# A change to a kernel

A Trainium2 kernel in Tile for eight cores. Each change is traced through the code before it is run; then its result is given, and at the end why.

## The inputs

From the reference program:

~~~python
D_MODEL = 1024
BATCH = 1
SEQ = 512
DEPTH = 1
GLA_HEADS = 4
GLA_QK = D_MODEL // 2
GLA_V = D_MODEL
GLA_DK = GLA_QK // GLA_HEADS
GLA_DV = GLA_V // GLA_HEADS
GLA_LOWRANK = 16
GLA_LOGIT_NORM = 16.0
HGRN_EXPAND = 128
HGRN_HEADS = D_MODEL // HGRN_EXPAND
HGRN_K = D_MODEL
HGRN_V = D_MODEL
HGRN_DV = HGRN_V // HGRN_HEADS
D_FF = ((8 * D_MODEL // 3 + 255) // 256) * 256
CONV_W = 3
CHUNK = 64
EPS = 1e-6
IN_SIZES = (GLA_QK, GLA_QK, GLA_V, GLA_V, GLA_LOWRANK,
            HGRN_K, HGRN_K, HGRN_V, HGRN_V, D_MODEL, D_MODEL)
D_IN = sum(IN_SIZES)
kernel_name = "hybrid_gla_hgrn2_convffn_adaln"
_drawn_inputs = setup_float32
def setup_float32(seed: int = 0) -> dict:
    key = jax.random.key(0)
    ks = jax.random.split(key, 20)
    def nrm(k, shape, scale):
        return jax.random.normal(k, shape, jnp.float32) * scale
    return {
        "x": nrm(ks[0], (BATCH, SEQ, D_MODEL), 1.0),
        "c": nrm(ks[1], (BATCH, D_MODEL), 1.0),
        "w_ada": nrm(ks[2], (DEPTH, D_MODEL, 6 * D_MODEL), 0.5 * D_MODEL ** -0.5),
        "b_ada": nrm(ks[3], (DEPTH, 6 * D_MODEL), 0.02),
        "norm_mix_w": 1.0 + nrm(ks[4], (DEPTH, D_MODEL), 0.02),
        "w_in": nrm(ks[5], (DEPTH, D_MODEL, D_IN), D_MODEL ** -0.5),
        "w_gk2": nrm(ks[6], (DEPTH, GLA_LOWRANK, GLA_QK), GLA_LOWRANK ** -0.5),
        "b_gk2": nrm(ks[7], (DEPTH, GLA_QK), 0.1),
        "gla_norm_w": 1.0 + nrm(ks[8], (DEPTH, GLA_DV), 0.02),
        "hgrn_lb": nrm(ks[9], (DEPTH + 1, HGRN_K), 0.1),
        "hgrn_norm_w": 1.0 + nrm(ks[10], (DEPTH, HGRN_DV), 0.02),
        "w_out": nrm(ks[11], (DEPTH, D_MODEL, D_MODEL), D_MODEL ** -0.5),
        "norm_ffn_w": 1.0 + nrm(ks[12], (DEPTH, D_MODEL), 0.02),
        "w_up": nrm(ks[13], (DEPTH, D_MODEL, 2 * D_FF), D_MODEL ** -0.5),
        "conv_w": nrm(ks[14], (DEPTH, CONV_W, 2 * D_FF), CONV_W ** -0.5),
        "conv_b": nrm(ks[15], (DEPTH, 2 * D_FF), 0.02),
        "w_down": nrm(ks[16], (DEPTH, D_FF, D_MODEL), D_FF ** -0.5),
        "final_norm_w": 1.0 + nrm(ks[17], (D_MODEL,), 0.02),
    }
def setup_float32(seed=0):
    import zlib
    import numpy as np
    out = dict(_drawn_inputs(seed))
    spreads = {}
    factors = {'b_ada': 2.736,
     'norm_mix_w': 8.0,
     'w_gk2': 2.728,
     'b_gk2': 8.0,
     'gla_norm_w': 27.145,
     'hgrn_lb': 8.0,
     'hgrn_norm_w': 22.985,
     'norm_ffn_w': 22.748,
     'conv_b': 21.99,
     'final_norm_w': 8.503}
    for name, (base, spread) in spreads.items():
        noise = np.random.default_rng([zlib.crc32(name.encode()), seed]).standard_normal(out[name].shape)
        drawn = base * np.exp(spread * noise) if base else spread * noise
        out[name] = __import__('jax').numpy.asarray(drawn.astype(out[name].dtype))
    for name, factor in factors.items():
        out[name] = (out[name] * factor).astype(out[name].dtype)
    return out
def setup_inputs():
    return {k: jnp.asarray(v).astype(jnp.bfloat16) for k, v in setup_float32(0).items()}
~~~

## The kernel

This version passes the check below.

~~~python
import numpy as np
import ml_dtypes
from concourse import mybir
import concourse.bass as bass
from concourse.alu_op_type import AluOpType as OP
BF = mybir.dt.bfloat16
F32 = mybir.dt.float32
ACT = mybir.ActivationFunctionType
AX = mybir.AxisListType
R8 = ("core_a", "core_b", "hbm")
R4 = ("core_a", "core_b")
EPS = 1e-6
OFF = dict(gq=0, gk=512, gv=1024, gg=2048, glr=3072, hq=3088, hf=4112, hi=5136, hg=6160, ma=7184, mb=8208)
def input_shard_spec():
    return {
        "c": (None, R8),
        "w_ada": (None, R8, None),
        "w_gk2": (None, None, R4),
        "b_gk2": (None, R4),
        "gla_norm_w": (None, "hbm"),
        "hgrn_lb": (None, R8),
    }
def kernel(tc, ins, outs):
    nc = tc.nc
    v, s, g, te = nc.vector, nc.scalar, nc.gpsimd, nc.tensor
    out = outs[0]
    NH, TN = 2, 256
    PC = ((0, 0, 32), (1, 0, 16), (1, 16, 16))
    pid = nc.sync.partition_id()
    ident_np = np.eye(128, dtype=np.float32).astype(ml_dtypes.bfloat16)
    pp_ = np.arange(128)[:, None] % 64
    mask_np = np.tile((np.arange(64)[None, :] >= pp_).astype(np.int16), (1, 4))
    sel_np = (np.arange(8)[:, None] // 2 == np.arange(8)[None, :] // 2).astype(np.float32) / 2
    ident_d = nc.inline_tensor(ident_np, name="c_ident")
    mask_d = nc.inline_tensor(mask_np, name="c_mask")
    sel_d = nc.inline_tensor(sel_np, name="c_sel")
    JM = ((0, 128), (1, 128), (2, 96))
    with tc.sbuf_pool(name="sb", bufs=1) as sb, tc.sbuf_pool(name="wk", bufs=1) as wk, \
            tc.psum_pool(name="ps", bufs=1) as ps, tc.manual_schedule(engines={
                mybir.EngineType.Activation, mybir.EngineType.SP, mybir.EngineType.DVE, mybir.EngineType.Pool, mybir.EngineType.PE}):
        def pj(name, shape=(128, 512), dt=F32):
            return ps.tile(list(shape), dt, name=name, tag="pj", bufs=3)
        def la(name, shape=(128, 512), dt=F32):
            return ps.tile(list(shape), dt, name=name, tag="la", bufs=2)
        def tl(name, shape, dt=F32, **kw):
            return sb.tile(list(shape), dt, name=name, **kw)
        def wt(name, shape, dt=F32, **kw):
            return wk.tile(list(shape), dt, name=name, **kw)
        c_sb = tl("c_sb", (128, 1), BF)
        c_act = tl("c_act", (128, 1), BF)
        wada = tl("wada", (128, 6144), BF, tag="wd")
        x_sb = tl("x_sb", (128, 4, 1024), BF, tag="xw")
        xo = tl("xo", (64, 1024), BF)
        xoT = tl("xoT", (128, 8, 64))
        hT = tl("hT", (128, 8, 512), BF)
        rowsA = tl("rowsA", (56, 128), BF)
        rowsB = tl("rowsB", (19, 128), BF)
        gt0 = tl("gt0", (1, 8))
        gt1 = tl("gt1", (1, 8))
        vec = tl("vec", (128, 80))
        cvr = tl("cvr", (8, 384), BF)
        cvv = tl("cvv", (128, 3, 8))
        ident = tl("ident", (128, 128), BF)
        mask = tl("mask", (128, 4, 64), mybir.dt.int16)
        rst = tl("rst", (128, 512))
        sel = tl("sel", (128, 8))
        wrow = tl("wrow", (128, 256), BF)
        one1024 = tl("one1024", (128, 128), BF)
        epsc = tl("epsc", (128, 1))
        wglr = tl("wglr", (128, 8, 32), BF)
        wgk0 = tl("wgk0", (16, 128), BF)
        wgs = tl("wgs", (128, 128), BF)
        whh = tl("whh", (128, 8, 2, 128), BF)
        wqk = tl("wqk", (128, 8, 2, 128), BF)
        wv = tl("wv", (128, 8, 2, 128), BF)
        wg = tl("wg", (128, 8, 4, 128), BF)
        wout = tl("wout", (128, 8, 1024), BF)
        wup = tl("wup", (128, 8, 2, 352), BF)
        adap = tl("adap", (128, 48))
        adag0 = tl("adag0", (128, 8, 16))
        adag1 = tl("adag1", (128, 8, 32))
        ada = tl("ada", (128, 48))
        ss = [tl(f"ss{h}", (128, 2)) for h in range(NH)]
        sx = [tl(f"sx{h}", (128, 2, 2)) for h in range(NH)]
        ssg = [tl(f"ssg{h}", (128, 8, 2)) for h in range(NH)]
        merged = [tl(f"merged{h}", (128, 8, 32), BF) for h in range(NH)]
        mg = [tl(f"mg{h}", (128, 8, 32), BF) for h in range(NH)]
        h2 = [[tl(f"h2{h}{i}", (128, 4, 32), BF) for i in range(2)] for h in range(NH)]
        H2 = [[tl(f"H2{h}{i}", (128, 8, 4, 32), BF) for i in range(2)] for h in range(NH)]
        hres = [tl(f"hres{h}", (128, 8, 32)) for h in range(NH)]
        hrs = [tl(f"hrs{h}", (128, 2, 8, 32), BF) for h in range(NH)]
        act = [[tl(f"act{p}{j}", (128, 8 * PC[p][2]), BF) for j in range(3)] for p in range(3)]
        pd = [[tl(f"pd{p}{q}", (128, 8, 4, PC[p][2]), BF) for q in range(2)] for p in range(3)]
        rv = [[tl(f"rv{p}{q}", (128, 8, 4, PC[p][2]), BF) for q in range(2)] for p in range(3)]
        fin = [tl(f"fin{h}", (128, 256), BF) for h in range(NH)]
        fin = [fin[0][:], fin[1][0:64], fin[1][64:128]]
        allt = [tl(f"allf{h}", (128, 8, 256), BF) for h in range(NH)]
        allf = [allt[0][:], allt[1][0:64], allt[1][64:128]]
        fmod = tl("fmod", (128, 8))
        gfb = tl("gfb", (128, 8), BF)
        identf = tl("identf", (128, 128))
        gfr = tl("gfr", (128, 1024), BF)
        shared = [adag0, adag1] + ssg + mg + H2[0] + H2[1] + rv[0] + rv[1] + rv[2] + allt
        with tc.collective(replica_groups=[list(range(8))], shared_outs=[t[:] for t in shared], sems=len(shared) + 4) as cc:
            semi = iter(cc.sems)
            def xchg(dst, src, **kw):
                sm = next(semi)
                n = cc.remote_dma_broadcast_einops(dst, src, remote_sem=sm, **kw)
                cc.wait_inc(sm, n, acquire=[dst])
            D = nc.sync.dma_start
            GD = nc.gpsimd.dma_start
            gate_i = [0]
            def gate(dep):
                i = gate_i[0]
                gate_i[0] += 1
                D(out=gt1[0:1, i:i + 1], in_=dep)
            D(out=c_sb[:], in_=ins["c"].rearrange("o p -> p o"))
            D(out=wada[:, 0:2048], in_=ins["w_ada"][0, :, 0:2048])
            D(out=rowsA[0:48, :], in_=ins["b_ada"][0].rearrange("(k p) -> k p", p=128))
            D(out=rowsA[48:56, :], in_=ins["norm_mix_w"][0].rearrange("(k p) -> k p", p=128))
            xr = ins["x"][0].rearrange("(a p) d -> p a d", p=128)
            for a in range(4):
                D(out=x_sb[:, a, :], in_=xr[:, a, :])
            W = ins["w_in"][0].rearrange("(k p) c -> p k c", p=128)
            GD(out=ident[:], in_=ident_d[:])
            g.memset(wglr[:], 0.0)
            GD(out=wgk0[:], in_=ins["w_gk2"][0])
            zz = tl("zz", (128, 128), BF)
            epsr = tl("epsr", (1, 128))
            oner = tl("oner", (1, 32))
            nhalf = tl("nhalf", (128, 1))
            g.memset(nhalf[:], -0.5)
            v.memset(epsr[:], EPS)
            v.memset(oner[:], 1.0)
            v.memset(cvr[:], 0.0)
            v.memset(zz[:], 0.0)
            v.memset(one1024[:], 1.0 / 1024)
            g.tensor_copy(identf[:], ident[:])
            v.memset(epsc[:], EPS)
            v.memset(wgs[:], 0.0)
            def warm(dep, n):
                pw = ps.tile([128, 512], F32, name="pw", tag="u", bufs=1)
                for _ in range(n):
                    te.matmul(pw[:], zz[:, 0:128], dep, start=True, stop=True)
            s.activation(c_act[:], c_sb[:], ACT.Silu)
            s.preload_act_table_set("natural_log_exp_and_others")
            rs = tl("rs", (128, 2, 4))
            lnx = tl("lnx", (128, 4))
            rstd = tl("rstd", (128, 4))
            pa = la("pa", (128, 16))
            for i in range(16):
                te.matmul(pa[:, i:i + 1], wada[:, i * 128:i * 128 + 128], c_act[:], start=True, stop=True)
            v.tensor_copy(adap[:, 0:16], pa[:])
            sm0 = next(semi)
            n0 = cc.remote_dma_broadcast_einops(adag0[:], adap[:, 0:16], remote_sem=sm0, repeat="R p f -> S p R f")
            g.tensor_copy(gt0[0:1, 0:1], adap[0:1, 0:1])
            GD(out=wglr[:, :, 0:16], in_=W[:, :, OFF["glr"]:OFF["glr"] + 16])
            gate(gt0[0:1, 0:1])
            cc.wait_inc(sm0, n0, acquire=[adag0[:]])
            pv = la("pv", (128, 80), BF)
            te.transpose(pv[:, 0:56], rowsA[:], ident[0:56, 0:56])
            dg = tl("dg", (128, 4, 128), BF)
            amod = tl("amod", (128, 8))
            PT = ("o", "la", "pj", "o", "la", "o", "la", "pj")
            pts = {}
            def x_sq(a):
                junk = wt("junk", (128, 1024), BF, tag="bd", bufs=2)
                s.activation(junk[:, 0:512], x_sb[:, a, 0:512], ACT.Square, accum_out=rs[:, 0, a:a + 1])
                v.scalar_tensor_tensor(junk[:, 512:1024], x_sb[:, a, 512:1024], 1.0, x_sb[:, a, 512:1024], op0=OP.mult, op1=OP.mult,
                                       accum_out=rs[:, 1, a:a + 1])
                v.tensor_tensor(rs[:, 0, a:a + 1], rs[:, 0, a:a + 1], rs[:, 1, a:a + 1], op=OP.add)
                if a < 3:
                    warm(x_sb[:, a, 0:512], 2)
            def x_rstd(a, n=1):
                s.activation(lnx[:, a:a + n], rs[:, 0, a:a + n], ACT.Ln, bias=epsc[:], scale=1.0 / 1024)
                s.activation(rstd[:, a:a + n], lnx[:, a:a + n], ACT.Exp, scale=-0.5)
            def x_dg(a):
                v.tensor_scalar(dg[:, a, :], ident[:], rstd[:, a:a + 1], None, op0=OP.mult)
            def x_pt(k, a):
                if k not in pts:
                    pts[k] = ps.tile([128, 512], F32, name="pt", tag=PT[k], bufs=dict(o=2, la=2, pj=3)[PT[k]])
                te.matmul(pts[k][:, a * 128:a * 128 + 128], x_sb[:, a, k * 128:k * 128 + 128], dg[:, a, :], start=True, stop=True)
            def x_ev(k):
                if k % 2 == 0:
                    v.tensor_scalar(hT[:, k, :], pts[k][:], amod[:, k:k + 1], ada[:, k:k + 1], op0=OP.mult, op1=OP.add)
                else:
                    s.activation(hT[:, k, :], pts[k][:], ACT.Identity, bias=ada[:, k:k + 1], scale=amod[:, k:k + 1])
            x_sq(0)
            x_sq(1)
            v.tensor_copy(vec[:, 0:56], pv[:, 0:56])
            x_rstd(0)
            x_sq(2)
            x_dg(0)
            x_sq(3)
            x_rstd(1, 2)
            x_rstd(3)
            x_dg(1)
            x_dg(2)
            v.tensor_reduce(ada[:, 0:16], adag0[:].rearrange("p r f -> p f r"), axis=AX.X, op=OP.add)
            v.tensor_tensor(ada[:, 0:16], ada[:, 0:16], vec[:, 0:16], op=OP.add)
            x_dg(3)
            v.scalar_tensor_tensor(amod[:], ada[:, 8:16], 1.0, vec[:, 48:56], op0=OP.add, op1=OP.mult)
            g.memset(rst[:], 1.0)
            g.memset(rst[:].rearrange("p (n u) -> p n u", u=64)[:, :, 0], 0.0)
            KK = [wt(f"KK{h}", (128, 2, 4, 128), BF) for h in range(NH)]
            scm = [wt(f"scm{h}", (128, 4, 128), BF) for h in range(NH)]
            for h in range(NH):
                g.memset(KK[h][:, :, :, 32:64], 0.0)
                g.memset(scm[h][:], 0.0)
            phf = pj("phf")
            phq = pj("phq")
            def hk(k, w, dst):
                te.matmul(dst[:], whh[:, k, w, :], hT[:, k, :], start=k == 0, stop=k == 7)
            for a in range(4):
                for k in range(5):
                    x_pt(k, a)
            warm(x_sb[:, 3, 0:512], 1)
            head = (pid // 2) * 128
            own = pid * 128
            cof = pid * 352
            def wl(dst, n, off):
                D(out=dst, in_=W[:, :, bass.ds(OFF[n] + off, 128)])
            wl(whh[:, :, 1, :], "hf", own)
            wl(whh[:, :, 0, :], "hq", own)
            D(out=rowsB[0:1, :], in_=ins["b_gk2"][:, :])
            D(out=rowsB[1:3, :], in_=ins["hgrn_lb"][:, :])
            D(out=rowsB[3:11, :], in_=ins["norm_ffn_w"][0].rearrange("(k p) -> k p", p=128))
            D(out=rowsB[11:19, :], in_=ins["final_norm_w"].rearrange("(k p) -> k p", p=128))
            wl(wqk[:, :, 1, :], "gk", head)
            wl(wqk[:, :, 0, :], "gq", head)
            wl(wv[:, :, 0, :], "gv", own)
            wl(wv[:, :, 1, :], "hi", own)
            for i, n in enumerate(("gg", "hg", "ma", "mb")):
                wl(wg[:, :, i, :], n, own)
            D(out=mask[:].rearrange("p a c -> p (a c)"), in_=mask_d[:])
            D(out=sel[:], in_=sel_d[bass.ds(pid, 1), :].broadcast_to([128, 8]))
            D(out=wrow[:, 0:128], in_=ins["gla_norm_w"][:, :].broadcast_to([128, 128]))
            D(out=wrow[:, 128:256], in_=ins["hgrn_norm_w"][:, :].broadcast_to([128, 128]))
            for a in range(2):
                D(out=wada[:, 2048 + a * 2048:4096 + a * 2048], in_=ins["w_ada"][0, :, 2048 + a * 2048:4096 + a * 2048])
            wdn = tl("wdn", (128, 4, 1024), BF, tag="xw")
            D(out=cvr[0:6, 0:352], in_=ins["conv_w"][0].rearrange("s (g c) -> (s g) c", g=2)[:, bass.ds(cof, 352)])
            D(out=cvr[6:8, 0:352], in_=ins["conv_b"][0].rearrange("(g c) -> g c", g=2)[:, bass.ds(cof, 352)])
            D(out=xo[0:32, :], in_=ins["x"][0, bass.ds(pid * 32, 32), :])
            for a in range(2):
                D(out=xo[32 + a * 16:48 + a * 16, :], in_=ins["x"][0, bass.ds(pid * 16 + 256 + a * 128, 16), :])
            wor = ins["w_out"][0].rearrange("(k p) d -> p k d", p=128)
            for k in range(0, 8, 2):
                D(out=wout[:, k:k + 2, :], in_=wor[:, k:k + 2, :])
            wur = ins["w_up"][0].rearrange("(k p) (g c) -> p k g c", p=128, g=2)
            def load_wup(k0, k1):
                for k in range(k0, k1, 2):
                    for gi in range(2):
                        D(out=wup[:, k:k + 2, gi, :], in_=wur[:, k:k + 2, gi, bass.ds(cof, 352)])
            load_wup(0, 2)
            for k in range(5):
                x_ev(k)
            for k in range(8):
                hk(k, 1, phf)
                if k < 3:
                    for a in range(4):
                        x_pt(k + 5, a)
                    x_ev(k + 5)
            s.preload_act_table_set("silu_and_others")
            pvb = la("pvb", (128, 20), BF)
            te.transpose(pvb[:, 0:19], rowsB[:], ident[0:19, 0:19])
            pg = la("pg")
            for k in range(8):
                jj = k % 4
                te.matmul(pg[32 * jj:32 * jj + 32, :], wglr[:, k, :], hT[:, k, :], start=k < 4, stop=k >= 4, tile_position=(0, 32 * jj))
            for k in range(8):
                hk(k, 0, phq)
            v.tensor_copy(vec[:, 72:75], pvb[:, 0:3])
            v.tensor_copy(vec[:, 56:72], pvb[:, 3:19])
            lbt = tl("lbt", (128, 6))
            v.tensor_tensor(lbt[:, 0:1], vec[:, 73:74], vec[:, 74:75], op=OP.subtract)
            s.activation(lbt[:, 1:2], lbt[:, 0:1], ACT.Tanh, scale=0.5)
            v.tensor_scalar(lbt[:, 2:3], lbt[:, 1:2], -0.25, 0.25, op0=OP.mult, op1=OP.add)
            v.tensor_scalar(lbt[:, 3:4], lbt[:, 1:2], 0.25, 0.75, op0=OP.mult, op1=OP.add)
            v.tensor_scalar(lbt[:, 4:5], lbt[:, 1:2], 0.25, -0.25, op0=OP.mult, op1=OP.add)
            bgk = tl("bgk", (128, 1))
            v.tensor_scalar(bgk[:], vec[:, 72:73], 1.0 / 16, None, op0=OP.mult)
            for j in range(4):
                v.tensor_scalar(wgs[32 * j:32 * j + 16, :], wgk0[:], 1.0 / 16, None, op0=OP.mult)
            def proj(dst, w):
                for k in range(8):
                    te.matmul(dst, w[:, k, :], hT[:, k, :], start=k == 0, stop=k == 7)
            glr = wt("glr", (128, 512), BF)
            pk = la("pk")
            th = wt("th", (128, 512))
            qs = wt("qs", (128, 512), BF)
            ab = wt("ab", (128, 512))
            mn = wt("mn", (128, 512))
            key = wt("key", (128, 512), BF)
            s.activation(th[:], phf[:], ACT.Tanh, scale=0.5)
            s.activation(qs[:], phq[:], ACT.Silu)
            s.preload_act_table_set("natural_log_exp_and_others")
            LG = wt("LG", (128, 2, 512))
            b = wt("b", (128, 2, 512))
            s.activation(LG[:, 1, :], th[:], ACT.Ln, bias=lbt[:, 3:4], scale=lbt[:, 2:3])
            v.tensor_copy(glr[:], pg[:])
            te.matmul(pk[:], wgs[:], glr[:], start=True, stop=True)
            v.tensor_scalar(key[:], th[:], lbt[:, 4:5], lbt[:, 2:3], op0=OP.mult, op1=OP.add)
            v.tensor_scalar(mn[:], pk[:], bgk[:], 0.0, op0=OP.add, op1=OP.min)
            s.activation(ab[:], pk[:], ACT.Abs, bias=bgk[:])
            s.activation(ab[:], ab[:], ACT.Exp, scale=-16.0)
            s.activation(ab[:], ab[:], ACT.Ln, bias=1.0)
            v.tensor_tensor_scan(b[:, 1, :], rst[:], LG[:, 1, :], 0.0, op0=OP.mult, op1=OP.add)
            vv = wt("vv", (128, 4, 256), BF)
            pvs = []
            def vvcp(a2):
                s.activation(vv[:, a2 * 2:a2 * 2 + 2, :], pvs[a2][:], ACT.Copy)
            pgk = ps.tile([128, 512], F32, name="pgk", tag="o", bufs=2)
            proj(pgk[:], wqk[:, :, 1, :])
            pgq = ps.tile([128, 512], F32, name="pgq", tag="o", bufs=2)
            proj(pgq[:], wqk[:, :, 0, :])
            for a2 in range(2):
                pvv = pj("pvv", (128, 2, 256))
                for a in range(2):
                    t0 = (a2 * 2 + a) * 128
                    for k in range(8):
                        te.matmul(pvv[:, a, :], hT[:, k, t0:t0 + 128], wv[:, k].rearrange("p g c -> p (g c)"), start=k == 0, stop=k == 7)
                pvs.append(pvv)
            e1 = wt("e1", (128, 2, 512), BF)
            e2 = wt("e2", (128, 2, 512), BF)
            qq = [wt(f"qq{h}", (128, 2, TN), BF) for h in range(NH)]
            kkf = [wt(f"kkf{h}", (128, 2, TN), BF) for h in range(NH)]
            qe = [wt(f"qe{h}", (128, 2, TN), BF) for h in range(NH)]
            kd = [wt(f"kd{h}", (128, 2, TN), BF) for h in range(NH)]
            ex = wt("ex", (128, 2, 48))
            sc_ = 128.0 ** -0.5
            def decay(hd):
                bh = b[:, hd, :]
                b4 = bh.rearrange("p (n u) -> p n u", u=32)
                bc = bh.rearrange("p (n u) -> p n u", u=64)
                bd = wt("bd", (128, 16, 32), bufs=2)
                v.tensor_tensor(bd[:], b4, b4[:, :, 15:16].broadcast_to([128, 16, 32]), op=OP.subtract)
                sm = wt("sm", (128, 48), bufs=2)
                g.tensor_copy(sm[:, 0:16], b4[:, :, 15])
                g.tensor_tensor(sm[:, 16:32].rearrange("p (n u) -> p n u", u=2),
                                bc[:, :, 63:64].broadcast_to([128, 8, 2]), bc[:, :, 15:48:32], op=OP.subtract)
                g.tensor_tensor(sm[:, 32:40], bc[:, :, 47], bc[:, :, 15], op=OP.subtract)
                g.tensor_copy(sm[:, 40:48], bc[:, :, 63])
                bdf = bd[:].rearrange("p n u -> p (n u)")
                s.activation(e2[:, hd, :], bdf, ACT.Exp, scale=-1.0)
                s.activation(e1[:, hd, :], bdf, ACT.Exp)
                s.activation(ex[:, hd, :], sm[:], ACT.Exp)
            def scaled_a(hd, h):
                cs = slice(h * TN, h * TN + TN)
                kh, qh, K = kkf[h][:, hd, :], qq[h][:, hd, :], KK[h]
                v.tensor_tensor(kh, (key if hd else pgk)[:, cs], e2[:, hd, cs], op=OP.mult)
                kk4 = kh.rearrange("p (n u) -> p n u", u=64)
                g.tensor_copy(K[:, hd, :, 0:32], kk4[:, :, 0:32])
                g.tensor_copy(K[:, hd, :, 96:128], kk4[:, :, 32:64])
                v.scalar_tensor_tensor(qh, (qs if hd else pgq)[:, cs], sc_, e1[:, hd, cs], op0=OP.mult, op1=OP.mult)
            def scaled_b(hd, h):
                exh = ex[:, hd, :]
                kh, qh, K = kkf[h][:, hd, :], qq[h][:, hd, :], KK[h]
                kk4 = kh.rearrange("p (n u) -> p n u", u=64)
                v.tensor_tensor(K[:, hd, :, 64:96], kk4[:, :, 0:32], exh[:, 32 + 4 * h:36 + 4 * h].unsqueeze(2).broadcast_to([128, 4, 32]), op=OP.mult)
                v.tensor_tensor(kd[h][:, hd, :].rearrange("p (n u) -> p n u", u=32), kh.rearrange("p (n u) -> p n u", u=32),
                                exh[:, 16 + 8 * h:24 + 8 * h].unsqueeze(2).broadcast_to([128, 8, 32]), op=OP.mult)
                (g if h else v).tensor_tensor(qe[h][:, hd, :].rearrange("p (n u) -> p n u", u=32), qh.rearrange("p (n u) -> p n u", u=32),
                                exh[:, 8 * h:8 * h + 8].unsqueeze(2).broadcast_to([128, 8, 32]), op=OP.mult)
            def scaled(hd, h):
                scaled_a(hd, h)
                scaled_b(hd, h)
            decay(1)
            g.tensor_scalar(wrow[:], wrow[:], 0.5, None, op0=OP.mult)
            vvcp(0)
            v.scalar_tensor_tensor(LG[:, 0, :], ab[:], -1.0 / 16, mn[:], op0=OP.mult, op1=OP.add)
            v.tensor_tensor_scan(b[:, 0, :], rst[:], LG[:, 0, :], 0.0, op0=OP.mult, op1=OP.add)
            decay(0)
            vvcp(1)
            s.preload_act_table_set("silu_and_others")
            scaled(1, 0)
            scaled(0, 0)
            def ada2_send():
                pb = la("pb", (128, 32))
                for i in range(32):
                    te.matmul(pb[:, i:i + 1], wada[:, 2048 + i * 128:2048 + i * 128 + 128], c_act[:], start=True, stop=True)
                v.tensor_copy(adap[:, 16:48], pb[:])
                xchg(adag1[:], adap[:, 16:48], repeat="R p f -> S p R f")
            S = {}
            G = [wt(f"G{h}", (128, 2, 256), BF) for h in range(NH)]
            def attn_a(h):
                pkt = la("pkt", (128, 2, 2, 128), BF)
                kdT = wt("kdT", (128, 2, 2, 128), BF, bufs=2)
                for hd in (1, 0):
                    for a in range(2):
                        te.transpose(pkt[:, hd, a, :], kd[h][:, hd, a * 128:a * 128 + 128], ident[:])
                psc = la("psc", (128, 2, 2, 64))
                for hd in (1, 0):
                    for c in range(4):
                        q0 = 64 * (c % 2)
                        te.matmul(psc[q0:q0 + 64, hd, c // 2, 0:32], KK[h][:, hd, c, 0:64], qq[h][:, hd, c * 64:c * 64 + 32], start=True, stop=True)
                        te.matmul(psc[q0:q0 + 64, hd, c // 2, 32:64], KK[h][:, hd, c, 64:128], qq[h][:, hd, c * 64 + 32:c * 64 + 64], start=True, stop=True)
                s.activation(kdT[:], pkt[:], ACT.Copy)
                sch = scm[h]
                for q0 in (0, 64):
                    v.copy_predicated(sch[q0:q0 + 64, :, q0:q0 + 64], mask[q0:q0 + 64], psc[q0:q0 + 64].rearrange("p a b c -> p (a b) c"))
                return kdT
            def attn_b(h, kdT, fill):
                sch = scm[h]
                oT = ps.tile([128, 2, 2, 128], F32, name="oT", tag="o", bufs=2)
                oTs[h] = oT
                U = [ps.tile([128, 4, 128], F32, name="U", tag="u", bufs=1), la("U1", (128, 4, 128))]
                for c in range(4):
                    for hd in (1, 0):
                        q0, ga = 64 * (c % 2), h * 2 + c // 2
                        te.matmul(U[c % 2][:, hd * 2 + c // 2, :], kdT[q0:q0 + 64, hd, c // 2, :], vv[q0:q0 + 64, ga, hd * 128:hd * 128 + 128], start=True, stop=True)
                for c in range(4):
                    for hd in (1, 0):
                        q0, gc, a = 64 * (c % 2), h * 4 + c, c // 2
                        prev = S.get((hd, gc))
                        dst = oT[q0:q0 + 64, a, hd, :]
                        te.matmul(dst, sch[:, hd * 2 + a, q0:q0 + 64], vv[:, h * 2 + a, hd * 128:hd * 128 + 128], start=True, stop=prev is None)
                        if prev is not None:
                            te.matmul(dst, qe[h][:, hd, c * 64:c * 64 + 64], prev[:], start=False, stop=True)
                        if gc < 7:
                            nx = tl(f"S{hd}{gc + 1}", (128, 128), BF)
                            u_ = U[c % 2][:, hd * 2 + a, :]
                            if prev is None:
                                s.activation(nx[:], u_, ACT.Copy)
                            else:
                                v.scalar_tensor_tensor(nx[:], prev[:], ex[:, hd, 40 + gc:41 + gc], u_, op0=OP.mult, op1=OP.add)
                            S[(hd, gc + 1)] = nx
                            yield
                    fill()
            sgs = {}
            def gates_mm(a):
                pgt = pj("pgt")
                sgs[a] = [pgt]
                for k in range(8):
                    te.matmul(pgt[:], hT[:, k, a * 128:a * 128 + 128], wg[:, k].rearrange("p g c -> p (g c)"), start=k == 0, stop=k == 7)
                    yield
            def gates_act(a):
                pgt = sgs[a][0]
                sg = wt("sg", (128, 256), BF, bufs=4)
                tm = wt("tm", (128, 256), BF, bufs=4)
                s.activation(sg[:], pgt[:, 0:256], ACT.Silu)
                s.activation(tm[:], pgt[:, 256:512], ACT.Tanh, scale=0.5)
                g.tensor_tensor(sg[:], sg[:], wrow[:], op=OP.mult)
                sgs[a] = [sg, tm]
            def gates_g(a):
                sg, tm = sgs[a]
                v.scalar_tensor_tensor(G[a // 2][:, a % 2, :], tm[:], 1.0, sg[:], op0=OP.add, op1=OP.mult)
            def run(*gens):
                gens = list(gens)
                while gens:
                    for q in list(gens):
                        try:
                            next(q)
                        except StopIteration:
                            gens.remove(q)
            def filler(gen, n):
                def f():
                    for _ in range(n):
                        next(gen, None)
                return f
            def stats(h, oT):
                for hd in (0, 1):
                    for a in range(2):
                        jq = wt("jq", (128, 128), BF, bufs=2)
                        s.activation(jq[:], oT[:, a, hd, :], ACT.Square, accum_out=sx[h][:, 1, a:a + 1] if hd else ss[h][:, a:a + 1])
                xchg(ssg[h][:], ss[h][:], repeat="R p f -> S p R f")
            def merge(h, oT):
                s8 = wt("s8", (128, 8, 2), bufs=2)
                rr = wt("rr", (128, 2, 2), bufs=2)
                v.tensor_tensor(s8[:], ssg[h][:], sel[:].unsqueeze(2).broadcast_to([128, 8, 2]), op=OP.mult)
                yield
                v.tensor_reduce(sx[h][:, 0, :], s8[:].rearrange("p r f -> p f r"), axis=AX.X, op=OP.add)
                if h == 0:
                    v.tensor_scalar(sx[h][:], sx[h][:], 1.0 / 128, EPS, op0=OP.mult, op1=OP.add)
                    g.tensor_tensor(rr[:], sx[h][:], nhalf[:].unsqueeze(2).broadcast_to([128, 2, 2]), op=OP.pow)
                else:
                    s.activation(rr[:], sx[h][:], ACT.Ln, bias=epsc[:], scale=1.0 / 128)
                    s.activation(rr[:], rr[:], ACT.Exp, scale=-0.5)
                yield
                pm = la("pm", (128, 2, 128), BF)
                m1 = [wt("m1", (128, 128), BF, bufs=2) for _ in range(2)]
                m2 = [wt("m2", (128, 128), BF, bufs=2) for _ in range(2)]
                for a in range(2):
                    v.scalar_tensor_tensor(m2[a][:], oT[:, a, 1, :], rr[:, 1, a:a + 1], G[h][:, a, 128:256], op0=OP.mult, op1=OP.mult)
                    yield
                    v.scalar_tensor_tensor(m1[a][:], oT[:, a, 0, :], rr[:, 0, a:a + 1], G[h][:, a, 0:128], op0=OP.mult, op1=OP.mult)
                    yield
                for a in range(2):
                    v.tensor_tensor(m1[a][:], m1[a][:], m2[a][:], op=OP.add)
                    te.transpose(pm[:, a, :], m1[a][:], ident[:])
                yield
                if h == 0:
                    v.tensor_copy(merged[h][:].rearrange("p r t -> p (r t)"), pm[:].rearrange("p a t -> p (a t)"))
                else:
                    v.tensor_copy(merged[h][:].rearrange("p r (a t) -> p r a t", a=2), pm[:].rearrange("p a (r t) -> p r a t", r=8))
                xchg(mg[h][:], merged[h][:], rearrange="R p S t -> S p R t")
                yield
            def bc8(ap, n):
                return ap.unsqueeze(2).broadcast_to([128, 8, n])
            def ada2_recv():
                v.tensor_reduce(ada[:, 16:48], adag1[:].rearrange("p r f -> p f r"), axis=AX.X, op=OP.add)
                v.tensor_tensor(ada[:, 16:48], ada[:, 16:48], vec[:, 16:48], op=OP.add)
                v.tensor_copy(gfb[:], ada[:, 40:48])
                v.scalar_tensor_tensor(fmod[:], ada[:, 32:40], 1.0, vec[:, 56:64], op0=OP.add, op1=OP.mult)
            def xo_conv():
                px = la("px", (128, 8, 64), BF)
                for k in range(8):
                    te.transpose(px[:, k, :], xo[:, k * 128:k * 128 + 128], ident[0:64, 0:64])
                s.activation(xoT[:], px[:], ACT.Copy)
                pc = la("pc", (128, 3, 8), BF)
                for j in range(3):
                    te.transpose(pc[:, j, :], cvr[:, j * 128:j * 128 + 128], ident[0:8, 0:8])
                s.activation(cvv[:], pc[:], ACT.Copy)
            pys = {}
            def post_mm(h):
                py = la("py", (128, 8, 32))
                pys[h] = py
                for j in range(8):
                    for r in range(8):
                        te.matmul(py[:, j, :], wout[:, r, j * 128:j * 128 + 128], mg[h][:, r, :], start=r == 0, stop=r == 7)
            def post(h, fill=lambda: None):
                py = pys[h]
                hr = hres[h][:]
                tmp = wt("tmp", (128, 8, 32), tag="y", bufs=2)
                v.tensor_tensor(tmp[:], py[:], bc8(ada[:, 16:24], 32), op=OP.mult)
                yield
                v.tensor_tensor(hr, tmp[:], xoT[:, :, h * 32:h * 32 + 32], op=OP.add)
                yield
                sq2 = wt("sq2", (128, 8, 32), BF, tag="sq3", bufs=2)
                s.activation(sq2[:], hr, ACT.Square)
                pq = la("pq", (128, 32))
                for j in range(8):
                    te.matmul(pq[:], one1024[:], sq2[:, j, :], start=j == 0, stop=j == 7)
                yield
                hA = wt("hA", (128, 8, 32), bufs=2)
                v.tensor_tensor(hA[:], hr, bc8(fmod[:], 32), op=OP.mult)
                fill()
                r2 = wt("r2", (128, 32), bufs=2)
                s.activation(r2[:], pq[:], ACT.Ln, bias=epsc[:])
                s.activation(r2[:], r2[:], ACT.Exp, scale=-0.5)
                for i in (0, 4):
                    v.tensor_tensor(hA[:, i:i + 4], hA[:, i:i + 4], r2[:].unsqueeze(1).broadcast_to([128, 4, 32]), op=OP.mult)
                yield
                for i in (0, 1):
                    v.tensor_tensor(h2[h][i][:], hA[:, 4 * i:4 * i + 4], ada[:, 24 + 4 * i:28 + 4 * i].unsqueeze(2).broadcast_to([128, 4, 32]), op=OP.add)
                    xchg(H2[h][i][:].rearrange("p r k t -> p r (k t)"), h2[h][i][:].rearrange("p k t -> p (k t)"), repeat="R p f -> S p R f")
                yield
            ub = {}
            pus, cah = {}, {}
            PEC = {(p, j): ((), (0,), ((), (0,), (0, 1))[j])[p] for p in range(3) for j in range(3)}
            def cw(j, gi, si):
                return cvv[0:JM[j][1], j, si * 2 + gi:si * 2 + gi + 1]
            dgws = []
            def diag_w(n, pool=False):
                if not dgws:
                    dgws.append(tl("dgw", (128, 18, 128), BF, tag="wd"))
                    dgws.append(iter(range(18)))
                for _ in range(n):
                    i = next(dgws[1])
                    j, gi, si = i // 6, i // 3 % 2, i % 3
                    sc = cvv[:, j, si * 2 + gi:si * 2 + gi + 1]
                    if pool:
                        g.tensor_scalar(dgws[0][:, i, :], ident[:], sc, None, op0=OP.mult)
                    else:
                        s.activation(dgws[0][:, i, :], ident[:], ACT.Copy, scale=sc)
            def up(p, j, mid=lambda: None):
                m = JM[j][1]
                h, t0, tn = PC[p]
                pu = pus[(p, j)] = pj("pu", (128, 2, 8 * tn))
                for i in range(2):
                    for gi in range(2):
                        for k in range(4 * i, 4 * i + 4):
                            te.matmul(pu[0:m, gi, :], wup[:, k, gi, j * 128:j * 128 + m], H2[h][i][:, :, k % 4, t0:t0 + tn],
                                      start=k == 0 and gi == 0, stop=k == 7 and gi == 1)
                        if (i, gi) == (1, 0):
                            mid()
            def conv(p, j, hook=lambda: None, fill=lambda: None):
                m, n = JM[j][1], 8 * PC[p][2]
                pu = pus[(p, j)]
                u = ub[(p, j)] = tl(f"ub{p}{j}", (128, 2, n + 2), BF)
                if p == 0:
                    g.memset(u[0:m, :, 0:2], 0.0)
                else:
                    pn = 8 * PC[p - 1][2]
                    g.tensor_copy(u[0:m, :, 0:2], ub[(p - 1, j)][0:m, :, pn:pn + 2])
                cas = cah[(p, j)] = [None if gi in PEC[(p, j)] else wt(f"ca{n}", (128, n), BF, bufs=4) for gi in range(2)]
                if 0 in PEC[(p, j)]:
                    s.activation(u[0:m, :, 2:n + 2], pu[0:m], ACT.Copy)
                else:
                    s.activation(u[0:m, 0, 2:n + 2], pu[0:m, 0, :], ACT.Copy)
                    s.activation(cas[0][0:m], pu[0:m, 0, :], ACT.Identity, bias=cw(j, 0, 3), scale=cw(j, 0, 2))
                    s.activation(u[0:m, 1, 2:n + 2], pu[0:m, 1, :], ACT.Copy)
                hook()
                if 1 not in PEC[(p, j)]:
                    g.tensor_scalar(cas[1][0:m], u[0:m, 1, 2:n + 2], cw(j, 1, 2), cw(j, 1, 3), op0=OP.mult, op1=OP.add)
                for gi in range(2):
                    if gi in PEC[(p, j)]:
                        continue
                    for si in (1, 0):
                        v.scalar_tensor_tensor(cas[gi][0:m], u[0:m, gi, si:si + n], cw(j, gi, si), cas[gi][0:m], op0=OP.mult, op1=OP.add)
                        fill()
            def conv_pe(p, j):
                m, n = JM[j][1], 8 * PC[p][2]
                for gi in PEC[(p, j)]:
                    for si in range(3):
                        te.matmul(pus[(p, j)][0:m, gi, :], dgws[0][0:m, j * 6 + gi * 3 + si, 0:m], ub[(p, j)][0:m, gi, si:si + n], start=si == 0, stop=si == 2)
            def ffn_act(p, j):
                m, n = JM[j][1], 8 * PC[p][2]
                sl = wt(f"sl{n}", (128, n), BF, bufs=2)
                pu, cas = pus[(p, j)], cah[(p, j)]
                if cas[0] is None:
                    s.activation(sl[0:m], pu[0:m, 0, :], ACT.Silu, bias=cw(j, 0, 3))
                else:
                    s.activation(sl[0:m], cas[0][0:m], ACT.Silu)
                if cas[1] is None:
                    v.scalar_tensor_tensor(act[p][j][0:m, :], pu[0:m, 1, :], cw(j, 1, 3), sl[0:m], op0=OP.add, op1=OP.mult)
                else:
                    v.tensor_tensor(act[p][j][0:m, :], sl[0:m], cas[1][0:m], op=OP.mult)
            pps = {}
            def down_mm(p, js):
                n = 8 * PC[p][2]
                ni = 512 // n
                if p not in pps:
                    pps[p] = [ps.tile([128, ni, n], F32, name="pp", tag=tg, bufs=nb)
                              for tg, nb in (("o", 2), ("o", 2), ("u", 1), ("pj", 3))[0:8 // ni]]
                for j in js:
                    m = JM[j][1]
                    for jd in range(8):
                        i = jd % ni
                        te.matmul(pps[p][jd // ni][:, i, :], wdn[0:m, j, jd * 128:jd * 128 + 128], act[p][j][0:m, :],
                                  start=j == 0 and i == 0, stop=j == 2 and i == ni - 1)
            def down_x(p):
                def send(q):
                    xchg(rv[p][q][:].rearrange("p r i t -> p r (i t)"), pd[p][q][:].rearrange("p r i t -> p r (i t)"),
                         rearrange="R p S f -> S p R f")
                if p:
                    for q in range(2):
                        src = pps[p][q][:].rearrange("p i (r t) -> p r i t", r=8)
                        if q and p == 2:
                            v.tensor_copy(pd[p][q][:], src)
                        else:
                            s.activation(pd[p][q][:], src, ACT.Copy)
                        send(q)
                    return
                for q in range(4):
                    dst = pd[p][q // 2][:, :, (q % 2) * 2:(q % 2) * 2 + 2, :]
                    src = pps[p][q][:].rearrange("p i (r t) -> p r i t", r=8)
                    if q % 2:
                        v.tensor_copy(dst, src)
                        send(q // 2)
                    else:
                        s.activation(dst, src, ACT.Copy)
            pdn = {}
            def after_send(i):
                g.memset(gt0[0:1, i:i + 1], 0.0)
                gate(gt0[0:1, i:i + 1])
            def load_wdn():
                D(out=wdn[:, 0:2, :], in_=ins["w_down"][0, bass.ds(cof, 256), :].rearrange("(j p) d -> p j d", p=128))
                D(out=wdn[0:96, 2, :], in_=ins["w_down"][0, bass.ds(cof + 256, 96), :])
            pgf = []
            def gf_mm():
                for q in range(2):
                    pgf.append(pj("pgf", (128, 512)))
                    for i in range(4):
                        te.matmul(pgf[q][:, i * 128:i * 128 + 128], gfb[:, q * 4 + i:q * 4 + i + 1].broadcast_to([128, 128]), ident[:], start=True, stop=True)
                        yield
            def gf_copy(q):
                s.activation(gfr[:, q * 512:q * 512 + 512], pgf[q][:], ACT.Copy)
            def gf_scale():
                for j, m in JM:
                    v.tensor_tensor(wdn[0:m, j, :], wdn[0:m, j, :], gfr[0:m, :], op=OP.mult)
                    yield
            def final_res(p):
                h, t0, tn = PC[p]
                py = pj("pdn", (128, 8, tn)) if p != 1 else ps.tile([128, 8, tn], F32, name="pdn", tag="u", bufs=1)
                pdn[p] = py
                for i in range(2):
                    te.matmul(py[:], ident[:], hrs[h][:, i, :, t0:t0 + tn], start=i == 0, stop=False)
            def res_split(h):
                g.tensor_copy(hrs[h][:, 0], hres[h][:])
                g.tensor_tensor(hrs[h][:, 1], hres[h][:], hrs[h][:, 0], op=OP.subtract)
            def final_mm(p):
                py = pdn[p]
                for q in range(2):
                    for r in range(8):
                        te.matmul(py[:, 4 * q:4 * q + 4, :], ident[:], rv[p][q][:, r, :, :], start=False, stop=q == 1 and r == 7)
            r3s = {}
            def final(p):
                h, t0, tn = PC[p]
                py = pdn[p]
                n = 4 * tn
                yb = wt(f"yb{tn}", (128, 2, tn, 4), BF, bufs=1)
                sq3 = wt(f"sq{tn}", (128, 8, tn), BF, tag="sq3" if tn == 32 else "sq16", bufs=2 if tn == 32 else 1)
                s.activation(sq3[:], py[:], ACT.Square)
                v.tensor_tensor(yb[:].rearrange("p i t q -> p q i t"), py[:].rearrange("p (q i) t -> p q i t", i=2),
                                vec[:, 64:72].rearrange("p (q i) -> p q i", i=2).unsqueeze(3).broadcast_to([128, 4, 2, tn]), op=OP.mult)
                yield
                pq = la("pq3", (n, tn))
                if p < 2:
                    te.matmul(pq[:], epsr[:, 0:n], oner[:, 0:tn], start=True, stop=False)
                for j in range(8):
                    te.matmul(pq[:], one1024[:, 0:n], sq3[:, j, :], start=p == 2 and j == 0, stop=j == 7)
                pf = la("pf", (n, 2, 128))
                for i in range(2):
                    te.matmul(pf[:, i, :], yb[:, i].rearrange("p t q -> p (t q)"), ident[:], start=True, stop=True)
                r3 = r3s[p] = wt("r3", (128, 2), bufs=2)
                jr = wt("jr", (128, 32), bufs=2)
                v.scalar_tensor_tensor(jr[0:n, 0:tn], pq[:], 1.0, tsel[0:n, 0:tn], op0=OP.mult, op1=OP.mult, accum_out=r3[0:n, 0:1])
                if p == 2:
                    s.activation(r3[0:n, 0:1], r3[0:n, 0:1], ACT.Ln, bias=epsc[0:n])
                    s.activation(r3[0:n, 1:2], r3[0:n, 0:1], ACT.Exp, scale=-0.5)
                else:
                    g.tensor_tensor(r3[0:n, 1:2], r3[0:n, 0:1], nhalf[0:n], op=OP.pow)
                yield
                v.tensor_scalar(fin[p], pf[:].rearrange("p i d -> p (i d)"), r3[0:n, 1:2], None, op0=OP.mult)
                yield
                for c in (0, 2 * tn):
                    xchg(allf[p][c:c + 2 * tn, :, :], fin[p][c:c + 2 * tn, :], repeat="R p f -> S p R f")
                row = (0, 256, 384)[p]
                for c, q in ((0, D), (2 * tn, nc.scalar.dma_start if p == 2 else D)):
                    if p == 0 and c:
                        yield
                    q(out=out[0, row:row + 8 * tn, :].rearrange("(r t) (q d) -> (t q) r d", r=8, q=4)[c:c + 2 * tn], in_=allf[p][c:c + 2 * tn, :, :])
                yield
            oTs = {}
            gen = {a: gates_mm(a) for a in range(4)}
            def gchain():
                for a in range(4):
                    yield from gen[a]
                    gates_act(a)
            gg = gchain()
            filler(gg, 5)()
            scaled_a(0, 1)
            kdT0 = attn_a(0)
            filler(gg, 3)()
            run(attn_b(0, kdT0, filler(gg, 2)))
            scaled(1, 1)
            scaled_b(0, 1)
            gates_g(0)
            stats(0, oTs[0])
            kdT1 = attn_a(1)
            filler(gg, 3)()
            ada2_send()
            after_send(1)
            load_wup(2, 8)
            b1 = attn_b(1, kdT1, filler(gg, 2))
            mr0 = merge(0, oTs[0])
            filler(b1, 5)()
            filler(mr0, 2)()
            run(b1)
            gates_g(1)
            filler(mr0, 5)()
            stats(1, oTs[1])
            filler(gg, 5)()
            run(mr0)
            run(gg)
            xo_conv()
            s.preload_act_table_set("natural_log_exp_and_others")
            after_send(2)
            load_wdn()
            ada2_recv()
            run(gf_mm())
            warm(hT[:, 0, :], 4)
            post_mm(0)
            gates_g(2)
            gates_g(3)
            mr1 = merge(1, oTs[1])
            filler(mr1, 6)()
            diag_w(5, True)
            p0 = post(0)
            next(p0)
            warm(hT[:, 0, :], 2)
            next(mr1)
            next(p0)
            run(mr1)
            diag_w(2, True)
            filler(p0, 2)()
            tsel = tl("tsel", (128, 32))
            run(p0)
            diag_w(6, True)
            gf_copy(0)
            gf_copy(1)
            diag_w(5)
            warm(hT[:, 0, :], 6)
            post_mm(1)
            v.tensor_reduce(tsel[:], identf[:].rearrange("p (t q) -> p t q", q=4), axis=AX.X, op=OP.add)
            gs = gf_scale()
            next(gs)
            p1 = post(1)
            filler(p1, 2)()
            up(0, 0, mid=lambda: next(p1))
            run(p1)
            run(gs)
            s.preload_act_table_set("silu_and_others")
            conv(0, 0)
            up(0, 1)
            conv(0, 1, lambda: ffn_act(0, 0))
            res_split(0)
            up(0, 2)
            conv(0, 2, lambda: ffn_act(0, 1))
            res_split(1)
            up(1, 0)
            down_mm(0, (0,))
            conv(1, 0)
            ffn_act(0, 2)
            up(1, 1)
            conv_pe(1, 0)
            down_mm(0, (1,))
            conv(1, 1, lambda: ffn_act(1, 0))
            up(1, 2)
            conv_pe(1, 1)
            down_mm(0, (2,))
            conv(1, 2, lambda: (ffn_act(1, 1), down_x(0)))
            up(2, 0)
            conv_pe(1, 2)
            conv(2, 0, lambda: ffn_act(1, 2))
            down_mm(1, (0, 1))
            final_res(0)
            final_mm(0)
            f0 = final(0)
            next(f0)
            up(2, 1)
            conv_pe(2, 0)
            filler(f0, 2)()
            conv(2, 1, lambda: ffn_act(2, 0))
            down_mm(1, (2,))
            down_x(1)
            next(f0)
            up(2, 2)
            conv_pe(2, 1)
            conv(2, 2, lambda: ffn_act(2, 1))
            final_res(1)
            down_mm(2, (0,))
            conv_pe(2, 2)
            ffn_act(2, 2)
            down_mm(2, (1,))
            final_res(2)
            final_mm(1)
            f1 = final(1)
            next(f1)
            down_mm(2, (2,))
            down_x(2)
            next(f1)
            gate(r3s[1][0:1, 0:1])
            run(f0)
            s.preload_act_table_set("natural_log_exp_and_others")
            run(f1)
            final_mm(2)
            run(final(2))
~~~

## The check

Each version is built for the chip and then run in the instruction-level simulator with its race detector on. The run must end, and the outputs must be finite and agree with the reference within bounds. A version can fail by a data race, a semaphore race, a deadlock, NaN or inf, wrong values, a read of memory that it has not written, or a refusal by the build. The simulator fills memory that was never written with NaN and refuses most reads of bytes that still belong to an earlier tile. Tile gives a tile its slot at its first write; tiles of one tag take their slots in the order in which the code first writes them, while other ready work may be reordered; a deadlock over slots is found when the kernel is built.

## Change 1, to the kernel above

~~~diff
--- before.py
+++ after.py
@@ -760,40 +760,40 @@
             load_wdn()
             ada2_recv()
             run(gf_mm())
-            warm(hT[:, 0, :], 4)
             post_mm(0)
             gates_g(2)
             gates_g(3)
             mr1 = merge(1, oTs[1])
-            filler(mr1, 6)()
+            filler(mr1, 2)()
             diag_w(5, True)
             p0 = post(0)
             next(p0)
             warm(hT[:, 0, :], 2)
             next(mr1)
             next(p0)
-            run(mr1)
-            diag_w(2, True)
+            filler(mr1, 3)()
             filler(p0, 2)()
+            next(mr1)
             tsel = tl("tsel", (128, 32))
             run(p0)
+            run(mr1)
             diag_w(6, True)
             gf_copy(0)
             gf_copy(1)
             diag_w(5)
             warm(hT[:, 0, :], 6)
-            post_mm(1)
             v.tensor_reduce(tsel[:], identf[:].rearrange("p (t q) -> p t q", q=4), axis=AX.X, op=OP.add)
             gs = gf_scale()
             next(gs)
             p1 = post(1)
+            up(0, 0)
+            post_mm(1)
+            run(gs)
             filler(p1, 2)()
-            up(0, 0, mid=lambda: next(p1))
+            conv(0, 0)
+            up(0, 1, mid=lambda: next(p1))
             run(p1)
-            run(gs)
             s.preload_act_table_set("silu_and_others")
-            conv(0, 0)
-            up(0, 1)
             conv(0, 1, lambda: ffn_act(0, 0))
             res_split(0)
             up(0, 2)
~~~

### Trace

1. The diff in order.
 - `warm(hT[:, 0, :], 4)` goes: four matmuls into tag "u".
 - `filler(mr1, 6)()` becomes `filler(mr1, 2)()`: later merge(1) steps move (m1, m2, pm in tag "la").
 - `run(mr1)` and `diag_w(2, True)` go; `filler(mr1, 3)()`, `next(mr1)` and a later `run(mr1)` come. Touches pm, pq, the order of `next(semi)`, and the `dgw` indices.
 - `post_mm(1)` moves behind `up(0, 0)`: py (tag "la"), pu (tag "pj").
 - `run(gs)` and `conv(0, 0)` move earlier; the `mid` of p1 moves from `up(0, 0)` to `up(0, 1)`.

2. Removed warm. `pw` is written with `te.matmul(pw[:], zz[:, 0:128], dep, start=True, stop=True)` and nobody reads it. No later line reads it, so nothing is lost but PE activity.

3. merge(1) counted by its yields: 1 s8, 2 rr, 3 m2[0], 4 m1[0], 5 m2[1], 6 m1[1], 7 the transposes into pm, 8 the copy and `xchg(mg[h]...)`. New calls: 2 + 1 + 3 + 1 = 7 steps, then `run(mr1)` does the eighth. post(0) runs tmp, hr, then sq2/pq and hA/r2 in `filler(p0, 2)()`, then h2 in `run(p0)`. Every step still runs once.

4. Does the new order of tag "la" (2 slots) block? First writes are now px, pc, py0, pq0, pm, py1, pq1. py0 takes px's slot, pq0 pc's; pm needs py0 released, whose last read is the `tmp` multiply, issued earlier. py1 needs pq0, read by the Ln before; pq1 needs pm, read by the copy of step 8 in `run(mr1)`, before `post_mm(1)`. Each release precedes its claimant in code, so no cycle.

5. Semaphores: the two h2[0] exchanges now draw from `semi` ahead of mg[1]. Each `xchg` still takes its own semaphore, every core runs the same program, and the count of exchanges is unchanged. `up(0, 0)` reads H2[0], sent in `run(p0)`; `post_mm(1)` reads mg[1], sent in `run(mr1)`; both sends stand before the readers. How `cc.wait_inc` is placed is not in the printed lines, but no send depends on a later receive here.

6. Tag "pj" (3 slots): the order stays pgt3, pgf0, pgf1, pu00, pu01. pu01 takes pgf0's slot, read by `gf_copy(0)` before. p1: `filler(p1, 2)()` comes after `post_mm(1)` has set `pys[1]`; `next(p1)` in `up(0, 1)` does sq2 and pq into another bank than pu; `run(p1)` finishes before the Silu preload. `conv(0, 0)` uses Copy and Identity; the Trainium skill says cheap functions such as copy and identity sit in every set. `up(0, 0)` has the default `mid`. These close.

7. Now `diag_w`. It consumes `dgws.append(iter(range(18)))`, one index per diagonal block of `dgw` (128, 18, 128). Before: 5 + 2 + 6 + 5 = 18, covering indices 0 to 17. After: 5 + 6 + 5 = 16. The Pool calls write 0 to 4 and 5 to 10, and the ACT call `diag_w(5)` writes 11 to 15. No other call of `diag_w` is in the code. Indices 16 and 17 are not written.

8. Are 16 and 17 read? With `i // 6`, `i // 3 % 2`, `i % 3`: 16 is j=2, gi=1, si=1 and 17 is j=2, gi=1, si=2. `PEC = {(p, j): ((), (0,), ((), (0,), (0, 1))[j])[p] ...}`: for p=2, j=2 the inner tuple picks `(0, 1)`. So `conv_pe(2, 2)` runs gi=1, si=0, 1, 2 with lhsT `dgws[0][0:m, j * 6 + gi * 3 + si, 0:m]`, which is blocks 15, 16 and 17 over partitions 0 to 95. Other uses stop at 14: p=1 takes gi=0 only (0–2, 6–8, 12–14); (2, 1) takes 6–8. Only this last call meets the gap.

9. What stands in those bytes? `dgw` has `tag="wd"`, shared with `wada` in pool `sb` with bufs=1. Blocks 16 and 17 span columns 2048 to 2303 of the row, where `wada` held the part loaded by `D(out=wada[:, 2048 + a * 2048:...])`. They still belong to the earlier tile, since no instruction writes them under `dgw`. The simulator refuses that read; even an unguarded one would feed adaLN weights into the convolution of the last chunk.

10. Remaining places: `res_split(0)` and `res_split(1)` still follow hres of both halves; `gf_scale` still completes before `down_mm(0, (0,))`; `tsel` is still written before `final(0)`. Nothing else opens.

11. Weighing: the reordering closes on slots, semaphores and data. The dropped `diag_w(2, True)` leaves two diagonal blocks unwritten, and `conv_pe(2, 2)` reads them on every schedule. The forecast is a refusal of that read as bytes of the former `wada` tile, ahead of any comparison of values.

Verdict before the run: it reads memory that it has not written, or goes out of bounds (chance of passing: 3 in 100).

### Result

The version read memory that it had not written, or went out of bounds.

~~~text
concourse.bass_interp.WorkerFailure: Worker process crashed during simulation: 1 (exit code 1), 2 (exit code 1), 3 (exit code 1), 4 (exit code 1), 5 (exit code 1), 7 (exit code 1), 8 (exit code 1)
Worker 1 raised RuntimeError: Attempt to read data for sbuf tensor dgw_950 (id: 177) accessed memory that's potentially conflicting with
- wada_109 (line 46, id: 8)
(The other workers' errors are in this exception's `raised`, and on stderr.)
~~~

## Trying a fix

Steps 7 to 9 found it. Worker 1's dgw_950 (id 177) read reached bytes still belonging to wada_109 (line 46, id 8): blocks 16 and 17, unwritten since `diag_w(2, True)` went. Widening `diag_w(6, True)` restores 18 and keeps the original Pool/ACT split.

~~~diff
--- before.py
+++ after.py
@@ -778,5 +778,5 @@
             run(p0)
             run(mr1)
-            diag_w(6, True)
+            diag_w(8, True)
             gf_copy(0)
             gf_copy(1)
~~~

The calls now take 5 + 8 + 5 = 18 indices: Pool writes blocks 0 to 12, ACT 13 to 17, as in the passing kernel, so `conv_pe(2, 2)` reads only written blocks. The iterator of 18 is exactly used up and never overrun. No tile or space is added. The remaining risk is a fault in the reordered merge, post and up calls that the refused read hid; the slot orders of "la" and "pj" close on recounting, so a pass is likely. Chance of passing: 91 in 100.

The patched version passed the check.

The pass confirms that every block of `dgw` that a `conv_pe` call reads is now written before the read, and that the outputs of the reordered kernel agree with the reference within the bounds; the patched version was not run on a chip. The patch cures the fault and keeps every move of the change. It gives up only the dropping of two Pool multiplies, which now stand later than before. Restoring `diag_w(2, True)` behind `filler(mr1, 3)()` would also make up the count.

## Why change 1 failed

The rule comes from the code and the message: ahead of a read, the calls of `diag_w` together have to draw at least as many indices from the shared iterator as the number of the highest block that the read uses, plus one. A block that is skipped still belongs to the tile that held the slot before.

Before the change, the removed call made up the total, 5 + 2 + 6 + 5 = 18.

A chip would be harmed too (not run): by the code, leftover `w_ada` values would serve as convolution weights for two taps, with wrong results.

The trace in hindsight. Steps 7 to 9 decided it, and they hold when recounted: the total of 16, the reads of blocks 15 to 17, the limit of block 14 for the other users and columns 2048 to 2303.

Step 5 left open how `cc.wait_inc` is placed: by default the call executes nothing and holds no engine, and this core's later reads and writes of the buffers in `acquire=` wait for the count. The closures of steps 2 to 6 agree with the patched version, which keeps that order and passes. The trace named no second fault, and none showed.

To carry over. When a change removes or moves a call that draws from a shared iterator, add up what the remaining calls ahead of each reader draw and see that it is at least the highest index that the reader uses, plus one, especially where the tile's slot held an earlier tile.
